# A change to a kernel

A Trainium2 kernel in raw Bass. Each change is traced through the code before it is run; then its result is given, and at the end why.

## The inputs

From the reference program:

~~~python
D_MODEL = 1024
BATCH = 1
SEQ = 256
DEPTH = 1
DEC_BATCH = 1
DEC_SEQ = 64
PAST_LEN = 128
CHUNK = 64
QBLOCK = 128
GLA_HEADS = 4
GLA_DK = D_MODEL // 8
GLA_DV = D_MODEL // 4
GLA_LOW_RANK = 16
GLA_TAU = 16.0
SB_HEADS = 16
SB_DH = D_MODEL // SB_HEADS
N_GROUPS = 4
EXPERTS_PER_GROUP = 8
N_EXPERTS = N_GROUPS * EXPERTS_PER_GROUP
TOP_K_IN_GROUP = 2
EXPERT_FF = D_MODEL // 2
DEEPNORM_ALPHA = (2.0 * DEPTH) ** 0.25
DEEPNORM_BETA = (8.0 * DEPTH) ** -0.25
LN_EPS = 1e-5
GLA_QK = GLA_HEADS * GLA_DK
GLA_V = GLA_HEADS * GLA_DV
SB_W = SB_HEADS * SB_DH
IN_SPLITS = (GLA_QK, GLA_QK, GLA_V, GLA_V, GLA_LOW_RANK, SB_W, SB_W, SB_W, D_MODEL, D_MODEL)
IN_WIDTH = sum(IN_SPLITS)
IN_OFFSETS = tuple(int(o) for o in np.cumsum(IN_SPLITS)[:-1])
kernel_name = "streaming_gla_stickbreak_hmoe"
~~~

The reference program's inputs, by name, type and shape:

~~~text
x_prompt: float32 [1, 256, 1024]
x_sample: float32 [1, 64, 1024]
cache_sb_k: float32 [1, 1, 128, 16, 64]
cache_sb_v: float32 [1, 1, 128, 16, 64]
state_gla: float32 [1, 1, 4, 128, 256]
c_prompt: float32 [1, 1024]
c_sample: float32 [1, 1024]
w_cond: float32 [1, 1024, 6144]
b_cond: float32 [1, 6144]
w_in: float32 [1, 1024, 8208]
w_gla_a2: float32 [1, 16, 512]
b_gla_a: float32 [1, 512]
gla_norm_g: float32 [1, 4, 256]
w_branch_a: float32 [1, 1024, 1024]
w_branch_b: float32 [1, 1024, 1024]
w_out: float32 [1, 1024, 1024]
ln1_g: float32 [1, 1024]
ln1_b: float32 [1, 1024]
w_group: float32 [1, 1024, 4]
b_group: float32 [1, 4]
w_router: float32 [1, 1024, 32]
b_router: float32 [1, 32]
w_exp_gate: float32 [1, 32, 1024, 512]
w_exp_up: float32 [1, 32, 1024, 512]
w_exp_down: float32 [1, 32, 512, 1024]
ln2_g: float32 [1, 1024]
ln2_b: float32 [1, 1024]
~~~

## The kernel

This version passes the check below. Parts that the changes do not touch are left out, as marked.

~~~python
from contextlib import ExitStack
import concourse.bass as bass
from concourse import mybir
F32 = mybir.dt.float32
F32R = mybir.dt.float32r
BF16 = mybir.dt.bfloat16
I32 = mybir.dt.int32
ALU = mybir.AluOpType
ACT = mybir.ActivationFunctionType
AXX = mybir.AxisListType.X
P = 128
D = 1024
KT = D // P
SEQ, DSEQ, PAST = 256, 64, 128
T = SEQ + DSEQ
TR = (128, 128, 64)
TC = (slice(0, 128), slice(128, 256), slice(256, 320))
GH, DK, DV = 4, 128, 256
SH, SD = 16, 64
# ... lines 20 to 23 left out
FT = FF // P
# ... lines 25 to 30 left out
SLOTS = 64
OVER = (2 * T) // SLOTS
ROUNDS = -(-T // SLOTS) - 1
CB = 512
CW = KT * CB
DENSE_RING = 2
HI_SLOT, COND_SLOT = 2, 3
RING = 9
LAST_ORDER = (0, 2, 1)
LEVELS = 8
# ... lines 41 to 61 left out
    def project(name, i, matrix, first, engine="act"):
# ... lines 63 to 99 left out
PROJ_BANKS = 3
PROJECTIONS = [n for n, g in enumerate(GROUPS) if g[0] not in EXTRA + ("lra", "out")]
# ... lines 102 to 105 left out
def build(nc, a, out):
    ctx = ExitStack()
    with ctx:
        def sb(name, shape, dt=F32, stack=ctx):
            return stack.enter_context(nc.sbuf_tensor(name, shape, dt))
        def sem(name):
            return ctx.enter_context(nc.semaphore(name))
        ident = sb("ident", [P, P])
# ... lines 114 to 131 left out
        total = sb("total", [P, GH])
        eps_col = sb("eps_col", [P, 1])
        stats = sb("stats", [P, 12, 12])
# ... lines 135 to 141 left out
        w_hi = sb("w_hi", [P, KT, CB], F32R, s0_)
        s0_.close()
# ... lines 144 to 154 stand in the diff
        s0 = sb("s0", [P, GH, DV], F32, s1)
# ... lines 156 to 163 stand in the diff
        h_hi = sb("h_hi", [P, KT, T], F32R, s1)
        on = sb("on", [P, 3, D], F32, s1)
        s1_ = ExitStack()
        h_lo1 = sb("h_lo1", [P, KT, T], F32R, s1_)
        s1_.close()
        obT = sb("obT", [P, KT, T], F32, s1)
        ckT = sb("ckT", [P, KT, P], F32, s1)
        cv = sb("cv", [P, D], F32, s1)
        s1_ = ExitStack()
        w_lo.append(sb("w_lo2", [P, KT, CB], F32R, s1_))
        s1_.close()
# ... lines 175 to 183 left out
        s1_.close()
        sp_ = [sb(f"sp{i}", [P, 512], F32, s1) for i in range(2)]
        wgt = [sb(f"wgt{i}", [P, 512], F32, s1) for i in range(2)]
        s1_ = ExitStack()
        w_lra_lo = sb("w_lra_lo", [P, KT, RANK], F32R, s1_)
        s1_.close()
        w_lra = sb("w_lra", [P, KT, RANK], F32, s1)
        crow = sb("crow", [P, P], F32, s1)
        lraT = ab[1][0:32, 0:T]
        wa2 = sp_[1][0:32, :]
        rows = ab[0][:, 0:P]
        xt = vb
# ... lines 196 to 206 stand in the diff
        m_hi = sb("m_hi", [P, KT, T], F32R, s2_)
        m_lo = sb("m_lo", [P, KT, T], F32R, s2_)
        s2_.close()
# ... lines 210 to 280 left out
        hbuf = nc.dram_tensor("expert_inputs", [2 * T, CB], F32, kind="Internal").ap()
        bank = [ctx.enter_context(nc.psum_tensor(f"bank{i}", [P, 512], F32)) for i in range(8)]
# ... lines 283 to 289 stand in the diff
            flag_ready xr_ps pick_ready plan_ps plan_ready gfr_ps gf_ready gates_stored attn_gate_in expert_gate_in onehot_ready
            first_ps first_in half_ps half_in xg_t xg_ready gu_ps gs_ready hrow_ready he_t he_ready down_ps ys_ready scattered0
# ... lines 292 to 294 left out
        S = {n: sem(n) for n in names}
        chunk_in = [sem(f"chunk_in{i}") for i in range(RING + 1)]
        class Chain:
            def __init__(self, eng, s):
                self.eng, self.s, self.n = eng, s, 0
            def add(self, ins):
                self.n += 1
                return ins.then_inc(self.s, 1)
# ... lines 303 to 316 left out
        SRC = {"cond": a["w_cond"][0], "in": a["w_in"][0], "ba": a["w_branch_a"][0], "bb": a["w_branch_b"][0],
# ... lines 318 to 327 left out
        def _(sp):
            def expert_chunk(e, q, slot):
                s = chunk_in[slot]
                dst = ring[slot]
                if q < 2:
                    w = (a["w_exp_gate"], a["w_exp_up"])[q][0]
                    src = w[bass.ds(e, 1)].rearrange("e (p k) n -> p (e k n)", k=KT)
                    sp.dma_start(dst[:, :], src).then_inc(s, 16)
                else:
                    src = a["w_exp_down"][0][bass.ds(e, 1)].rearrange("e (p f) n -> p (e f n)", f=FT)
                    sp.dma_start(dst[:, :], src).then_inc(s, 16)
# ... lines 339 to 353 left out
            for i in sorted(range(ND), key=turn):
# ... lines 355 to 358 left out
                if slot == COND_SLOT and len(before) == 1:
                    sp.wait_ge(S["go_ps"], 6)
                    sp.wait_ge(S["st_ready"], 4)
# ... lines 362 to 368 left out
                src = SRC[name].rearrange("(k p) n -> p k n", p=P)[:, :, c0:c0 + CB]
                dst = cond_slot if slot == COND_SLOT else ring[slot]
                sp.dma_start(dst[:, :].rearrange("p (k n) -> p k n", k=KT), src).then_inc(arrived(i)[0], 16)
# ... lines 372 to 389 left out
            for h, (freed_by, landed) in enumerate(((S["half_ps"], (S["half_in"],) * 2), (S["gu_ps"], chunk_in[0:2]))):
                sp.wait_ge(freed_by, 1)
                for q in range(2):
                    src = (a["w_exp_gate"], a["w_exp_up"])[q][0][3].rearrange("(p k) n -> p (k n)", k=KT)
# ... lines 394 to 434 left out
        def _(pool):
# ... lines 436 to 462 left out
            for n in range(1, LEVELS):
                size = 2 ** n
# ... lines 465 to 498 left out
            def rest(upto):
                while rests[0] < min(upto, len(PROJECTIONS)):
                    n = rests[0]
                    slot, c = DENSE[GROUPS[PROJECTIONS[n]][3]][2], slice((n % 4) * P, (n % 4 + 1) * P)
                    raw = ring[slot][:, :].rearrange("p (k n) -> p k n", k=KT)
                    pool.wait_ge(S["hi_ready"], n + 1)
                    pool.tensor_tensor(w_lo_of[slot][:, :, c], raw[:, :, c], w_hi[:, :, c].bitcast(F32), ALU.subtract)\
                        .then_inc(S["lo_ready"], 1)
                    rests[0] += 1
# ... lines 508 to 511 left out
            for k in range(1, KT, 2):
                pool.wait_ge(S["h_act"], k // 2 + 1)
                pool.tensor_tensor(h_lo1[:, k, :], htmp[k], h_hi[:, k, :].bitcast(F32), ALU.subtract)\
                    .then_inc(S["h_pool"], 1)
            second = PROJECTIONS.index(group_index("qb", 0))
# ... lines 517 to 532 stand in the diff
            pool.wait_ge(S["gla_stored"], 16 * 6)
            pool.dma_start(x1[:, 0:2, :], a["x_prompt"][0].rearrange("(t p) d -> p t d", p=P)).then_inc(S["x1_in"], 16)
            pool.dma_start(x1[0:64, 2, :], a["x_sample"][0]).then_inc(S["x1_in"], 16)
            rest(PROJECTIONS.index(group_index("ba", 0)) + 3)
            pool.dma_start(w_route[:, :, 0:NG], a["w_group"][0].rearrange("(k p) n -> p k n", p=P)).then_inc(S["x1_in"], 16)
            pool.dma_start(w_route[:, :, NG:NG + E], a["w_router"][0].rearrange("(k p) n -> p k n", p=P)).then_inc(S["x1_in"], 16)
            rest(PROJECTIONS.index(group_index("ba", 0)) + 4)
            pool.dma_start(b_route[:, 0:NG], a["b_group"][0].partition_broadcast(P)).then_inc(S["x1_in"], 16)
            pool.dma_start(b_route[:, NG:NG + E], a["b_router"][0].partition_broadcast(P)).then_inc(S["x1_in"], 16)
            rest(len(PROJECTIONS))
# ... lines 543 to 600 left out
            pool.memset(comb[2][SLOTS:P, 0:D], 0.0).then_inc(S["base_ready"], 1)
# ... lines 602 to 615 left out
        def _(act):
            ch = Chain(act, S["act_chain"])
            X = nc.scalar
# ... lines 619 to 627 left out
            def take(name, i):
                n = g[0]
                assert GROUPS[n][:2] == (name, i)
                src = bank[n % PROJ_BANKS]
                act.wait_ge(S["proj_ready"], n + 1)
                if name == "cr":
                    ins = X.activation(crow[:, :], src[:, 0:P], ACT.Copy)
                elif name == "ct":
                    ins = X.activation(mod[:, 4 * i:4 * i + 4, :], src[:, 0:P].rearrange("p (m c) -> p m c", c=32)[:, :, 0:2],
                                       ACT.Copy)
# ... lines 638 to 648 stand in the diff
                    ins = X.activation(vtmp[i % 2], src[:, 0:T], ACT.Copy)
# ... lines 650 to 656 stand in the diff
                ins.then_inc(S["taken_act"], 1)
                g[0] += 1
                if n in PROJECTIONS:
                    high(PROJECTIONS.index(n) + 3)
# ... lines 661 to 663 left out
            def deviation(i0, n):
                X.activation(rstd[:, i0:i0 + n], mv[:, i0:i0 + n, 1], ACT.Sqrt, bias=eps_col[:, 0:1])\
# ... lines 666 to 674 left out
            X.activation(w_lra_hi[:, :, :], w_lra[:, :, :], ACT.Copy).then_inc(S["lra_hi"], 1)
            def modulate(k):
                for g_, c in ((0, slice(0, SEQ)), (1, slice(SEQ, T))):
                    ch.add(X.activation(htmp[k][:, c], htmp[k][:, c], ACT.Identity, bias=mod[:, k, g_:g_ + 1],
                                        scale=mod[:, KT + k, g_:g_ + 1]))
                ch.done()
                X.activation(h_hi[:, k, :], htmp[k], ACT.Copy).then_inc(S["h_act"], 1)
            act.wait_ge(S["xt_ready"], 10)
# ... lines 683 to 689 left out
            act.dma_start(s0[:, :, :], a["state_gla"][0, 0].rearrange("h k v -> k h v")).then_inc(S["misc_in"], 16)
            def high(n):
# ... lines 692 to 699 left out
                X.activation(w_hi[:, :, c], raw[:, :, c], ACT.Copy).then_inc(S["hi_ready"], 1)
# ... lines 701 to 708 left out
            for t in range(3):
                act.wait_ge(S["xla_ps"], t + 1)
                ch.add(X.activation(la[0:TR[t], t, :], bank[3 + t][0:TR[t], :], ACT.Abs))
                if t < 2:
                    take("ka", t)
            ch.done()
            for t in range(3):
                ch.add(X.activation(la[0:TR[t], t, :], la[0:TR[t], t, :], ACT.Exp, scale=-1.0))
            ch.done()
            take("ka", 2)
            for t in range(3):
                X.activation(la[0:TR[t], t, :], la[0:TR[t], t, :], ACT.Ln, bias=1.0).then_inc(S["exp_ready"], 1)
            take("ka", 3)
            for i in range(KT):
                take("va", i)
# ... lines 724 to 731 stand in the diff
                extras()
                if i % 2 == 1 and i // 2 < LEVELS:
                    level_exp(i // 2 + 1)
# ... lines 735 to 743 stand in the diff
            act.dma_start(out["sb_v_sample"][0, 0].rearrange("s h d -> s (h d)"), vb[0:64, 2, :]).then_inc(S["gla_stored"], 16)
            for p in range(2):
                act.wait_ge(S["st_ready"], p + 1)
                act.dma_start(out["gla_state_prompt"][0, 0].rearrange("h k v -> k h v")[:, 2 * p:2 * p + 2, :],
                              sp_[p][:, :].rearrange("p (h v) -> p h v", h=2)).then_inc(S["gla_stored"], 16)
            for p in range(2):
                act.wait_ge(S["st_ready"], p + 3)
# ... lines 751 to 764 left out
            def soft_log():
                for b in ab:
                    X.activation(b[:, :], b[:, :], ACT.Ln, bias=1.0).then_inc(S["l_ready"], 1)
            def weights(h):
                act.wait_ge(S["rest_ready"], h + 1)
                X.activation(wgt[h % 2][:, :], bank[4 + h % 4][:, :], ACT.Exp).then_inc(S["w_ready"], 1)
            gates = [(n, i) for n in ("ga", "gta", "gtb") for i in range(8)]
            done = 0
            act.wait_ge(S["go_ps"], 6)
# ... lines 774 to 789 left out
            for j in range(KT):
                act.wait_ge(S["o_taken"], j + 1)
                X.activation(ob_hi[:, j, :], obT[:, j, :], ACT.Copy).then_inc(S["ob_hi_ready"], 1)
# ... lines 793 to 798 left out
            for j in range(KT):
# ... lines 800 to 802 left out
                X.activation(oa_hi[:, j, :], ga[:, j, :], ACT.Copy).then_inc(S["oa_hi_ready"], 1)
# ... lines 804 to 806 left out
            def high_out(q):
# ... lines 808 to 810 left out
                X.activation(hi, raw, ACT.Copy).then_inc(S["wo_hi"], 1)
            for j in range(KT):
# ... lines 813 to 819 left out
                X.activation(m_hi[:, j, :], gta[:, j, :], ACT.Copy).then_inc(S["m_hi_ready"], 1)
            high_out(7)
            def modulated(t, c):
                g_, m = t // 2, TR[t]
                act.wait_ge(S["norm_t"], 2 * t + c + 1)
                for j in range(4):
                    k = 4 * c + j
                    last = X.activation(h2T[:, k, TC[t]], bank[NORM_BANKS[t][c]][:, j * P:j * P + m], ACT.Identity,
                                        bias=mod[:, 24 + k, g_:g_ + 1], scale=mod[:, 32 + k, g_:g_ + 1])
                last.then_inc(S["h2_act"], 1)
            def modulated_rows(n):
                t, c = divmod(n, 2)
                act.wait_ge(S["hb_t"], n + 1)
                dst = hf[0:TR[t], t, :].rearrange("r (b p q) -> r p b q", b=2, q=4)[:, 64 * c:64 * c + 64]
# ... lines 834 to 856 left out
            X.activation(r4[1][:, :, :], r4[0][:, :, :], ACT.Exp).then_inc(S["ex_out"], 1)
            act.wait_ge(S["ex_in"], 2)
            X.activation(r1[:, 5, :], r1[:, 4, :], ACT.Exp).then_inc(S["ex_out"], 1)
            def silu(n, gs=gs):
                act.wait_ge(S["gu_ps"], n + 1)
                X.activation(gs[SLOTS:P, :], bank[1][0:SLOTS, :], ACT.Silu).then_inc(S["gs_ready"], 1)
            act.wait_ge(S["first_ps"], 1)
            X.activation(xrow[0][:, :], bank[2][:, :], ACT.Copy).then_inc(S["first_in"], 1)
# ... lines 865 to 871 left out
            for e in range(3 + (E - 7) // 3 * 3, E - 1):
                silu(e)
                if e + 2 in slot_rows:
                    act.wait_ge(S["slots_ps"], e + 5 - E)
                    X.activation(slot_rows[e + 2], bank[7][:, 0:T], ACT.Copy).then_inc(S["slots_ready"], 1)
                if e >= E - 4:
                    t = e - (E - 4)
                    X.activation(x1[0:TR[t], t, :], x1[0:TR[t], t, :], ACT.Copy, scale=ALPHA).then_inc(S["x1_scaled"], 1)
# ... lines 880 to 889 left out
            for i, t in enumerate(LAST_ORDER):
                act.wait_ge(S["nrm_sum"], 9 + i)
                deviation(t, 1)
                if i == 1:
                    act.wait_ge(S["shift_ready"], 1)
                    for c in range(2):
                        X.activation(x1[:, 0, c * CB:c * CB + CB], fin_bank(0, c), ACT.Identity, bias=shift[:, 0:1],
                                     scale=rstd[:, 0:1]).then_inc(S["normed_first"], 1)
            for t in (2, 0, 1):
                act.wait_ge(*((S["fin_ready"], LAST_ORDER.index(t)) if t else (S["fin_ready0"], 2)))
                dst = out["y_prompt"][0][t * P:t * P + P, :] if t < 2 else out["y_sample"][0]
                act.dma_start(dst, x1[0:TR[t], t, :]).then_inc(S["stored"], 16)
            act.wait_ge(S["stored"], 16 * 5)
        @block.tensor
        def _(pe):
# ... lines 905 to 915 left out
            nc.tensor.transpose(bank[7][:, 0:72], rows[0:72, :], ident[0:72, 0:72]).then_inc(S["cols_t"], 1)
# ... lines 917 to 923 left out
            def close(ins):
                g[0] += 1
                ins.then_inc(S["proj_ready"], 1)
# ... lines 927 to 929 left out
            def cond_rows(idle=0):
# ... lines 931 to 934 left out
                for k in range(KT):
                    for m in range(4):
                        last = mm(b[32 * m:32 * m + 32, 0:P], silu_c[:, k, :], w[:, k, m * P:m * P + P], start=(k == 0),
                                  stop=(k == KT - 1), skip_group_check=True)
                close(last)
            def cond_turn():
# ... lines 941 to 943 left out
                close(nc.tensor.transpose(b[:, 0:P], crow[:, :], ident[:, :]))
            def extras():
                while GROUPS[g[0]][0] in EXTRA:
                    name, i = GROUPS[g[0]][:2]
                    {"cr": cond_rows, "ct": cond_turn}.get(name, lambda: value_turn(name, i))()
# ... lines 949 to 957 stand in the diff
            pe.wait_ge(S["xn_ready"], 3)
            for k in range(KT):
                for t in range(2):
                    c = (k % 2) * SEQ + t * P
                    last = nc.tensor.transpose(bank[3 + k // 2][:, c:c + P], xn[:, t, k * P:k * P + P], ident[:, :])
                if k % 2:
                    last.then_inc(S["xn_t"], 1)
            for k in range(KT):
                c = (k % 2) * SEQ + (k // 2) * DSEQ
                last = nc.tensor.transpose(bank[7][:, c:c + DSEQ], xn[0:DSEQ, 2, k * P:k * P + P], ident[0:DSEQ, 0:DSEQ])
# ... lines 968 to 1007 left out
            for h in range(GH):
                b = bank[3 + h]
                hs = slice(h * DK, h * DK + DK)
                mm(b[:, 0:SEQ], la[:, 0, hs], tri_tau[:, :], start=True, stop=False, skip_group_check=True)
                mm(b[:, 128:SEQ], la[:, 1, hs], tri_tau[:, 0:P], start=False, stop=True, skip_group_check=True)
                mm(b[:, SEQ:T], la[0:64, 2, hs], tri_tau[0:64, 0:64], start=False, stop=True, skip_group_check=True)\
# ... lines 1014 to 1017 left out
            def level(n):
                lhs, rhs = (ka, qa) if n == 0 else (pd[n % 2], pd[n % 2])
                if n:
                    pe.wait_ge(S["pd_ready"], n)
                else:
# ... lines 1023 to 1038 stand in the diff
                extras()
            for i in range(24):
                second(i)
                if i % 2 == 0 and 1 <= i // 2 <= LEVELS + 1:
                    level(i // 2 - 1)
# ... lines 1044 to 1052 stand in the diff
                last = nc.tensor.transpose(bank[6 + j // 4][:, (j % 4) * P:(j % 4 + 1) * P],
                                           ck[j // 4][:, (j % 4) * P:(j % 4 + 1) * P], ident[:, :])
            last.then_inc(S["ck_t"], 1)
            pe.wait_ge(S["ket_ready"], 3)
            pe.wait_ge(S["ck_ready"], 2)
            for p in range(2):
                b = bank[6 + p]
                for h in (2 * p, 2 * p + 1):
                    c = slice((h % 2) * DV, (h % 2 + 1) * DV)
                    hv = slice(h * DV, h * DV + DV)
                    for t in range(2):
# ... lines 1064 to 1075 stand in the diff
                b = bank[5 + n % 3]
                if n == 1:
                    pe.wait_ge(S["st_ready"], 1)
                elif n == 2:
                    pe.wait_ge(S["st_ready"], 2)
                elif n >= 3:
                    pe.wait_ge(S["go_ready"], n - 2)
                for h in (2 * p, 2 * p + 1):
                    c = slice((h % 2) * DV, (h % 2 + 1) * DV)
                    hv = slice(h * DV, h * DV + DV)
                    if t == 0:
                        last = mm(b[:, c], acc[:, 0, h, :], va[:, 0, hv], start=True, stop=True)
                    elif t == 1:
# ... lines 1089 to 1096 stand in the diff
                if j < 2:
                    pe.wait_ge(S["go_ready"], 6)
                else:
                    pe.wait_ge(S["w_ready"], 2 * j - 2)
                for z, r in heads:
                    mm(z[:, :], ident_b[:, :], mask_sb[:, :], start=True, stop=False, skip_group_check=True)
                for z, r in heads:
                    mm(z[:, 0:256], kb[r, j, 0:128], qb[r, j, 0:256], start=False, stop=False, skip_group_check=True)
                for z, r in heads:
                    mm(z[:, 256:384], kb[r, j, 128:256], qb[r, j, 128:256], start=False, stop=False, skip_group_check=True)
                for z, r in heads:
                    mm(z[:, 384:448], ckT[r, j, :], qb[r, j, SEQ:T], start=False, stop=False, skip_group_check=True)
# ... lines 1109 to 1111 left out
            def rest(h):
                z, s = bank[4 + h % 4], (sp_hi[h % 2], sp_lo[h % 2])
                pe.wait_ge(S["sp_ready"], h + 1)
                for part in s:
                    mm(z[:, :], tri_r[:, :], part[:, :], start=False, stop=False, skip_group_check=True)
                for i, part in enumerate(s):
                    mm(z[:, 128:256], ones_r[:, :], part[:, 256:384], start=False, stop=False, skip_group_check=True)
                    last = mm(z[:, 384:448], ones_r[:, :], part[:, 448:512], start=False, stop=(i == 1), skip_group_check=True)
                last.then_inc(S["rest_ready"], 1)
            def attend(j):
                b = bank[3]
                heads = [(slice(64 * (h % 2), 64 * (h % 2) + 64), slice(h * SD, h * SD + SD), wgt[h % 2])
                         for h in (2 * j, 2 * j + 1)]
                pe.wait_ge(S["w_ready"], 2 * j + 2)
                if j == 0:
                    pe.wait_ge(S["st_ready"], 4)
# ... lines 1128 to 1298 left out
            def gate_up(n, s, turn, xg=xg, ks=range(KT)):
# ... lines 1300 to 1302 left out
                for k in ks:
                    for q in range(2):
                        last = mm(bank[1][64 * q:64 * q + 64, :], xg[:, k % 4, k // 4, :],
                                  ring[s + q][:, k * FF:k * FF + FF], start=(k == 0), stop=(k == KT - 1),
                                  skip_group_check=True)
# ... lines 1308 to 1361 left out
            def add_rows(e, t, start, stop):
                pe.wait_ge(S["ys_ready"], e + 1)
                pe.wait_ge(S["slots_ready"], e + 3 - E)
                for c in range(2):
                    half = slice(64 * c, 64 * c + 64)
                    last = mm(fin_bank(t, c), slot_rows[e][half, TC[t]], ystage[e % 3][half, :], start=start, stop=stop,
                              skip_group_check=True)
# ... lines 1369 to 1384 left out
            def add_base(t, stop):
# ... lines 1386 to 1388 left out
                for c in range(2):
                    last = mm(fin_bank(t, c), ident[:, 0:TR[t]], comb[t][:, c * CB:c * CB + CB], start=False, stop=stop,
                              skip_group_check=True)
# ... lines 1392 to 1401 left out
        def _(dve):
# ... lines 1403 to 1441 left out
                ch.done()
                V.tensor_scalar(mod[:, 32:40, :], mod[:, 32:40, :], 1.0, None, ALU.add).then_inc(S["mod_ready"], 1)
# ... lines 1444 to 1453 stand in the diff
                dve.wait_ge(S["taken_act"], taken_count(group_index("ct", 2 + j), "act"))
                ch.done()
                for first in (4 * j, KT + 4 * j):
                    ch.add(V.tensor_tensor(mod[:, first:first + 4, :], mod[:, first:first + 4, :],
                                           cols[:, 16 + first:20 + first].unsqueeze(2).to_broadcast([P, 4, 2]), ALU.add))
# ... lines 1459 to 1463 left out
                for k in (4 * j, 4 * j + 2):
                    for g_, c in ((0, slice(0, SEQ)), (1, slice(SEQ, T))):
                        ch.add(V.tensor_scalar(htmp[k][:, c], htmp[k][:, c], mod[:, KT + k, g_:g_ + 1],
                                               mod[:, k, g_:g_ + 1], ALU.mult, ALU.add))
                    ch.done()
                    ch.add(V.tensor_copy(h_hi[:, k, :], htmp[k]))
                    ch.done()
                    V.tensor_tensor(h_lo1[:, k, :], htmp[k], h_hi[:, k, :].bitcast(F32), ALU.subtract)\
                        .then_inc(S["h_dve"], 1)
            for t in range(3):
                n = TR[t]
                dve.wait_ge(S["exp_ready"], t + 1)
                V.scalar_tensor_tensor(out=la[0:n, t, :], in0=bank[3 + t][0:n, :], scalar=0.0, in1=la[0:n, t, :],
# ... lines 1477 to 1491 stand in the diff
                if n >= 3:
                    dve.wait_ge(S["lev_ps"], n - 1)
                V.tensor_tensor(dl, mid.to_broadcast(list(bl.shape)), bl, ALU.subtract)
                V.tensor_tensor(dr, br, mid.to_broadcast(list(br.shape)), ALU.subtract).then_inc(S["dec_ready"], 1)
            def decayed(n):
                dl, dr, _ = halves(pd[n % 2], n)
                dve.wait_ge(S["exp_ready"], 3 + n)
                V.tensor_tensor(dl, dl, halves(ka, n)[0], ALU.mult)
                V.tensor_tensor(dr, dr, halves(qa, n)[1], ALU.mult).then_inc(S["pd_ready"], 1)
            def masked(n):
                dve.wait_ge(S["lev_ps"], n + 1)
# ... lines 1503 to 1519 stand in the diff
            dve.wait_ge(S["taken_act"], taken_count(group_index("ka", 3), "act"))
            log_decay(1)
# ... lines 1522 to 1524 left out
            for n in range(2, LEVELS + 1):
                decayed(n)
                masked(n - 1)
                if n < LEVELS:
# ... lines 1529 to 1541 stand in the diff
            for p in range(2):
# ... lines 1543 to 1552 stand in the diff
                m = TR[t]
                dve.wait_ge(S["go_ps"], n + 1)
                V.tensor_copy(on[0:m, t, p * 512:p * 512 + 512], bank[5 + n % 3][0:m, :])
                for h in range(2):
                    ins = V.bn_stats(stats[0:m, 4 * t + 2 * p + h, 0:6], bank[5 + n % 3][0:m, h * DV:h * DV + DV])
                ins.then_inc(S["go_ready"], 1)
            V.tensor_copy(tri_r[:, :], neg_tri[:, :])
            V.tensor_copy(ones_r[:, :], neg_ones[:, :])
            V.tensor_copy(h_lo2[:, :, :], h_lo1[:, :, :]).then_inc(S["h_moved"], 1)
            dve.wait_ge(S["go_ready"], 6)
            ch.done()
            for i in range(12):
                m = TR[i // 4]
                ch.add(V.bn_aggr(mv[0:m, i, :], stats[0:m, i, 0:6]))
# ... lines 1567 to 1648 left out
            for j in range(KT):
                n = g0 + KT + j
                dve.wait_ge(S["proj_ready"], n + 1)
                ins = V.tensor_tensor(gta[:, j, :], bank[n % PROJ_BANKS][:, 0:T], gta[:, j, :], ALU.mult)
                ins.then_inc(S["taken_dve"], 1)
# ... lines 1654 to 1663 left out
            def residual(t, c):
# ... lines 1665 to 1672 left out
                if c:
                    ch.done()
                    V.bn_aggr(mv[0:m, t, :], stats[0:m, t, :]).then_inc(S["nrm_sum"], 1)
# ... lines 1676 to 1708 left out
            V.tensor_tensor(lg[:, 0:2, :], bank[0][:, 0:80].rearrange("p (t n) -> p t n", t=2)[:, :, 0:NG + E],
                            b_route[:, :].unsqueeze(1).to_broadcast([P, 2, NG + E]), ALU.add).then_inc(S["lg_ready"], 1)
# ... lines 1711 to 1754 left out
            def one_hots(n, e, shift, turn):
# ... lines 1756 to 1761 left out
                src = pos[:, :, bass.ds(e, 1)].rearrange("p t e -> p (t e)")
                if shift is None:
                    V.tensor_copy(pcol[:, :], src).then_inc(S["pcol_ready"], 1)
                else:
                    V.tensor_scalar(pcol[:, :], src, shift, None, ALU.subtract).then_inc(S["pcol_ready"], 1)
# ... lines 1767 to 1792 left out
            def gated(n, gs=gs):
                dve.wait_ge(S["gs_ready"], n + 1)
                V.tensor_tensor(gs[0:SLOTS, :], gs[SLOTS:P, :], bank[1][SLOTS:P, :], ALU.mult).then_inc(S["hrow_ready"], 1)
            def turned(n):
                dve.wait_ge(S["he_t"], n + 1)
                V.tensor_copy(he[:, :, :].rearrange("p f s -> p (f s)"), bank[6][:, 0:FT * SLOTS]).then_inc(S["he_ready"], 1)
# ... lines 1799 to 1884 left out
            def final_stats(i, t):
# ... lines 1886 to 1890 left out
                V.bn_aggr(mv[0:m, t, :], stats[0:m, t, :]).then_inc(S["nrm_sum"], 1)
# ... lines 1892 to 1933 left out
~~~

## The check

Each version is built for the chip and then run in the instruction-level simulator with its race detector on. The run must end, and the outputs must be finite and agree with the reference within bounds. A version can fail by a data race, a semaphore race, a deadlock, NaN or inf, wrong values, a read of memory that it has not written, or a refusal by the build. The simulator fills memory that was never written with NaN and refuses most reads of bytes that still belong to an earlier tile.

## Change 1, to the kernel above

~~~diff
--- before.py
+++ after.py
@@ -144,11 +144,11 @@
         ring = [sb(f"ring{i}", [P, CW]) for i in range(DENSE_RING + 1)]
         s1 = ExitStack()
         levels = sb("levels", [P, LEVELS, P], F32, s1)
-        qa = sb("qa", [P, GH, T], F32, s1)
-        ka = sb("ka", [P, GH, T], F32, s1)
+        qa = sb("qa", [P, GH * T], F32, s1)
+        ka = sb("ka", [P, GH * T], F32, s1)
         la = sb("la", [P, 3, 512], F32, s1)
-        pd = [sb(f"pd{i}", [P, GH, T], F32, s1) for i in range(2)]
-        bt = sb("bt", [P, GH, T], F32, s1)
+        pd = [sb(f"pd{i}", [P, GH * T], F32, s1) for i in range(2)]
+        bt = sb("bt", [P, GH * T], F32, s1)
         va = sb("va", [P, 3, D], F32, s1)
         acc = sb("acc", [P, 3, GH, P], F32, s1)
         cross = sb("cross", [P, GH, P], F32, s1)
@@ -156,8 +156,7 @@
         s1_ = ExitStack()
         w_lra_hi = sb("w_lra_hi", [P, KT, RANK], F32R, s1_)
         s1_.close()
-        mtmp = sb("mtmp", [P, 2, 512], F32, s1)
-        mtmp_s = sb("mtmp_s", [DSEQ, GH, DSEQ], F32, s1)
+        sb("unused_levels", [P, 1280], F32, s1)
         s1_ = ExitStack()
         out_lo = [sb(f"out_lo{i}", [P, KT, CB], F32R, s1_) for i in range(2)]
         s1_.close()
@@ -196,11 +195,18 @@
         xn = on
         ck = wgt
         ke = pd[0]
-        htmp = [pd[k % 2][:, k // 2, :] for k in range(KT)]
+        xh = [x[:, :].rearrange("p (i t) -> p i t", i=GH) for x in pd]
+        htmp = [xh[k % 2][:, k // 2, :] for k in range(KT)]
+        def prompt(x):
+            return x[:, 0:GH * SEQ].rearrange("p (h t) -> p h t", h=GH)
+        def sample(x):
+            return x[:, GH * SEQ:GH * T].rearrange("p (h t) -> p h t", h=GH)
+        def keys(x, pair):
+            return x[:, GH * SEQ + pair * P:GH * SEQ + pair * P + P]
         vtmp = [sp_[0][:, 0:T], ab[0][:, 0:T]]
         ob_hi, ob_lo = h_hi, h_lo1
         ket = la
-        iota_i = bt[:, 0, 0:SLOTS].bitcast(I32)
+        iota_i = bt[:, 0:SLOTS].bitcast(I32)
         s1.close()
         s2 = ExitStack()
         s2_ = ExitStack()
@@ -283,7 +289,7 @@
         names = """const_ready rows_in x_in lra_in misc_in vecs_in x1_in cols_t silu_ready mod_ready xn_ready xn_t xt_ready
             h_dve h_act h_pool hi_ready lo_ready lra_hi lra_lo h_moved ob_hi_ready ob_lo_ready cond_in
             proj_ready taken_act taken_dve xla_ps la_ready b_ps b_ready dec_ready exp_ready pd_ready lev_ps
-            lev_taken lev_added kd_ready ke_ready ke_t ket_ready st_ps st_ready qe_ready go_ps go_ready ck_t
+            lev_taken kd_ready ke_ready ke_t ket_ready st_ps st_ready qe_ready go_ps go_ready ck_t
             ck_ready z_ready l_ready sp_ready rest_ready w_ready o_ready o_taken kb_t kb_tok on_ready on_t
             wo_hi wo_lo oa_ready oa_hi_ready oa_lo_ready sig_ready m_ready m_hi_ready m_lo_ready norm_ready
             norm_t hf_out gathered0 gathered1 gathered2 sidx_ready h2_dve h2_act lg_ps lg_ready ex_in ex_out rank_in rank_ps rep_in count_ps hb_t hb_ready
@@ -517,16 +523,6 @@
             rest(second)
             pool.wait_ge(S["proj_ready"], group_index("va", 3) + 1)
             pool.memset(kb[:, :, T:T + 64], 0.0)
-            for n in range(1, LEVELS):
-                rest(second + 2 * n + 5)
-                pool.wait_ge(S["lev_taken"], n + 1)
-                if n < LEVELS - 1:
-                    pool.tensor_tensor(acc[0:64, 2, :, 0:64], acc[0:64, 2, :, 0:64],
-                                       mtmp_s[:, :, :], ALU.add)
-                for t in range(2):
-                    last = pool.tensor_tensor(acc[:, t, :, :], acc[:, t, :, :],
-                                              mtmp[:, t, :].rearrange("p (h t) -> p h t", h=GH), ALU.add)
-                last.then_inc(S["lev_added"], 1)
             rest(PROJECTIONS.index(group_index("bb", 0)) + 3)
             pool.wait_ge(S["o_ready"], KT)
             pool.wait_ge(S["kb_t"], 6)
@@ -638,11 +634,13 @@
                 elif name == "lra":
                     ins = X.activation(lraT[0:RANK, :], src[0:RANK, 0:T], ACT.Copy)
                 elif name == "qa":
-                    ins = X.activation(qa[:, i, :], src[:, 0:T], ACT.Copy, scale=DK ** -0.5)
+                    X.activation(prompt(qa)[:, i, :], src[:, 0:SEQ], ACT.Copy, scale=DK ** -0.5)
+                    ins = X.activation(sample(qa)[:, i, :], src[:, SEQ:T], ACT.Copy, scale=DK ** -0.5)
                 elif name == "qb":
                     ins = X.activation(qb[:, i, :], src[:, 0:T], ACT.Copy, scale=SD ** -0.5)
                 elif name == "ka":
-                    ins = X.activation(ka[:, i, :], src[:, 0:T], ACT.Copy)
+                    X.activation(prompt(ka)[:, i, :], src[:, 0:SEQ], ACT.Copy)
+                    ins = X.activation(sample(ka)[:, i, :], src[:, SEQ:T], ACT.Copy)
                 elif name == "kb":
                     ins = X.activation(kb[:, i, 0:T], src[:, 0:T], ACT.Copy)
                 elif name in ("va", "vb"):
@@ -650,7 +648,8 @@
                 elif name in ("vat", "vbt"):
                     dst = va if name == "vat" else vb
                     X.activation(dst[:, 0:2, i * P:i * P + P], src[:, 0:2 * P].rearrange("p (t d) -> p t d", t=2), ACT.Copy)
-                    ins = X.activation(dst[0:64, 2, i * P:i * P + P], src[0:64, 2 * P:3 * P], ACT.Copy)
+                    r = slice(64, P) if name == "vat" and i // 2 % 2 else slice(0, 64)
+                    ins = X.activation(dst[r, 2, i * P:i * P + P], src[r, 2 * P:3 * P], ACT.Copy)
                 else:
                     dst = {"ga": ga, "gta": gta, "gtb": gtb}[name]
                     ins = X.activation(dst[:, i, :], src[:, 0:T], ACT.Copy)
@@ -724,8 +723,8 @@
                 extras()
             def level_exp(n):
                 act.wait_ge(S["dec_ready"], n)
-                c = T if n < 7 else SEQ
-                X.activation(pd[n % 2][:, :, 0:c], pd[n % 2][:, :, 0:c], ACT.Exp).then_inc(S["exp_ready"], 1)
+                c = GH * (T if n < 7 else SEQ)
+                X.activation(pd[n % 2][:, 0:c], pd[n % 2][:, 0:c], ACT.Exp).then_inc(S["exp_ready"], 1)
             second = [("qb", i) for i in range(8)] + [("kb", i) for i in range(8)] + [("vb", i) for i in range(8)]
             for i, (name, j) in enumerate(second):
                 take(name, j)
@@ -735,9 +734,11 @@
                 if i == 19:
                     act.wait_ge(S["lev_ps"], LEVELS + 1)
                     for h in range(GH):
-                        X.activation(pd[0][:, h, 0:SEQ], bt[:, h, 0:SEQ], ACT.Exp, scale=-1.0, bias=bt[:, h, SEQ - 1:SEQ])
-                        X.activation(pd[0][:, h, SEQ:T], bt[:, h, SEQ:T], ACT.Exp, scale=-1.0, bias=bt[:, h, T - 1:T])
-                        last = X.activation(pd[1][:, h, 0:DSEQ], bt[:, h, SEQ:T], ACT.Exp)
+                        for part in (prompt, sample):
+                            b = part(bt)[:, h, :]
+                            n = SEQ if part is prompt else DSEQ
+                            X.activation(part(ke)[:, h, :], b, ACT.Exp, scale=-1.0, bias=b[:, n - 1:n])
+                    last = X.activation(sample(pd[1]), sample(bt), ACT.Exp)
                     last.then_inc(S["kd_ready"], 1)
             act.wait_ge(S["taken_act"], taken_count(group_index("vbt", 7), "act"))
             act.dma_start(out["sb_v_prompt"][0, 0].rearrange("(t p) h d -> p t (h d)", p=P), vb[:, 0:2, :]).then_inc(S["gla_stored"], 16)
@@ -949,9 +950,11 @@
             def value_turn(name, i):
                 pe.wait_ge(S["taken_act"], taken_count(group_index(name[:2], i), "act"))
                 b = free_bank()
-                for t in range(3):
-                    last = nc.tensor.transpose(b[0:TR[t], t * P:t * P + P], vtmp[i % 2][:, TC[t]], ident[:, :])
-                close(last)
+                for t in range(2):
+                    nc.tensor.transpose(b[:, t * P:t * P + P], vtmp[i % 2][:, TC[t]], ident[:, :])
+                high = name == "vat" and i // 2 % 2
+                close(nc.tensor.transpose(b[0:P if high else DSEQ, 2 * P:3 * P], vtmp[i % 2][:, T - P if high else SEQ:T],
+                                          ident[:, :]))
             pe.wait_ge(S["silu_ready"], 1)
             cond_rows()
             cond_turn()
@@ -1023,16 +1026,19 @@
                     pe.wait_ge(S["b_ready"], 1)
                 if n == LEVELS:
                     for h in range(GH):
-                        last = mm(bank[6][:, h * P:h * P + P], lhs[:, h, TC[0]], rhs[:, h, TC[1]], start=True, stop=True)
+                        last = mm(bank[6][:, h * P:h * P + P], prompt(lhs)[:, h, TC[0]], prompt(rhs)[:, h, TC[1]], start=True, stop=True)
                     last.then_inc(S["lev_ps"], 1)
                     return
                 if n:
                     pe.wait_ge(S["lev_taken"], n)
                 for h in range(GH):
                     for t in range(2):
-                        last = mm(bank[3 + t][:, h * P:h * P + P], lhs[:, h, TC[t]], rhs[:, h, TC[t]], start=True, stop=True)
-                    if n < 7:
-                        last = mm(bank[5][0:64, h * 64:h * 64 + 64], lhs[:, h, SEQ:T], rhs[:, h, SEQ:T], start=True, stop=True)
+                        last = mm(bank[3 + t][:, h * P:h * P + P], prompt(lhs)[:, h, TC[t]], prompt(rhs)[:, h, TC[t]],
+                                  start=True, stop=True)
+                if n < 7:
+                    for p in range(2):
+                        last = mm(bank[5][:, p * P:p * P + P], keys(lhs, p), keys(rhs, p),
+                                  start=True, stop=True)
                 last.then_inc(S["lev_ps"], 1)
             def second(i):
                 feat(h_hi, h_lo1)
@@ -1044,9 +1050,9 @@
             pe.wait_ge(S["ke_ready"], 1)
             pe.wait_ge(S["lev_taken"], LEVELS + 1)
             for t in range(3):
-                n = TR[t]
-                for h in range(GH):
-                    last = nc.tensor.transpose(bank[3 + t][0:n, h * P:h * P + P], ke[:, h, TC[t]], ident[:, :])
+                for h in range(GH if t < 2 else 2):
+                    last = nc.tensor.transpose(bank[3 + t][:, h * P:h * P + P],
+                                               prompt(ke)[:, h, TC[t]] if t < 2 else keys(ke, h), ident[:, :])
                 last.then_inc(S["ke_t"], 1)
             pe.wait_ge(S["misc_in"], 64)
             for j in range(KT):
@@ -1064,12 +1070,11 @@
                         last = mm(b[:, c], ket[:, t, h * DK:h * DK + DK], va[:, t, hv], start=(t == 0), stop=(t == 1))
                 last.then_inc(S["st_ps"], 1)
             for p in range(2):
-                b = bank[3 + p]
                 for h in (2 * p, 2 * p + 1):
-                    c = slice((h % 2) * DV, (h % 2 + 1) * DV)
-                    last = mm(b[:, c], ket[0:64, 2, h * DK:h * DK + DK], va[0:64, 2, h * DV:h * DV + DV], start=True, stop=True)
+                    r = slice(64 * (h % 2), 64 * (h % 2) + 64)
+                    last = mm(bank[3 + h % 2][:, p * DV:p * DV + DV], ket[r, 2, p * DK:p * DK + DK], va[r, 2, h * DV:h * DV + DV],
+                              start=True, stop=True, skip_group_check=True)
                 last.then_inc(S["st_ps"], 1)
-            pe.wait_ge(S["lev_added"], LEVELS - 1)
             pe.wait_ge(S["qe_ready"], 1)
             for n in range(6):
                 t, p = divmod(n, 2)
@@ -1089,8 +1094,9 @@
                         mm(b[:, c], cross[:, h, :], va[:, 0, hv], start=True, stop=False)
                         last = mm(b[:, c], acc[:, 1, h, :], va[:, 1, hv], start=False, stop=True)
                     else:
-                        mm(b[0:64, c], acc[0:64, 2, h, 0:64], va[0:64, 2, hv], start=True, stop=False)
-                        last = mm(b[0:64, c], pd[1][:, h, 0:DSEQ], s0[:, h, :], start=False, stop=True)
+                        r = slice(64 * (h % 2), 64 * (h % 2) + 64)
+                        mm(b[0:64, c], acc[r, 2, h // 2, 0:64], va[r, 2, hv], start=True, stop=False)
+                        last = mm(b[0:64, c], sample(pd[1])[:, h, :], s0[:, h, :], start=False, stop=True)
                 last.then_inc(S["go_ps"], 1)
             def scores(j):
                 heads = [(bank[4 + h % 4], slice(64 * (h % 2), 64 * (h % 2) + 64)) for h in (2 * j, 2 * j + 1)]
@@ -1444,10 +1450,10 @@
             for i in range(4):
                 dve.wait_ge(S["xn_t"], i + 1)
                 for r in range(2):
-                    V.tensor_copy(pd[r][:, i, 0:SEQ], bank[3 + i][:, r * SEQ:r * SEQ + SEQ]).then_inc(S["xt_ready"], 1)
+                    V.tensor_copy(xh[r][:, i, 0:SEQ], bank[3 + i][:, r * SEQ:r * SEQ + SEQ]).then_inc(S["xt_ready"], 1)
             dve.wait_ge(S["xn_t"], 5)
             for r in range(2):
-                V.tensor_copy(pd[r][:, :, SEQ:T], bank[7][:, r * SEQ:r * SEQ + SEQ].rearrange("p (i c) -> p i c", i=4))\
+                V.tensor_copy(xh[r][:, :, SEQ:T], bank[7][:, r * SEQ:r * SEQ + SEQ].rearrange("p (i c) -> p i c", i=4))\
                     .then_inc(S["xt_ready"], 1)
             dve.wait_ge(S["xt_ready"], 10)
             for j in range(2):
@@ -1477,15 +1483,13 @@
                                        op0=ALU.min, op1=ALU.subtract).then_inc(S["la_ready"], 1)
             dve.wait_ge(S["b_ps"], GH)
             for h in range(GH):
-                last = V.tensor_copy(bt[:, h, :], bank[3 + h][:, 0:T])
+                V.tensor_copy(prompt(bt)[:, h, :], bank[3 + h][:, 0:SEQ])
+                last = V.tensor_copy(sample(bt)[:, h, :], bank[3 + h][:, SEQ:T])
             last.then_inc(S["b_ready"], 1)
             def halves(t, n):
                 size = 2 ** n
-                if n < 7:
-                    v = t[:, :, :].rearrange("p h t -> p (h t)").rearrange("p (b c) -> p b c", c=size)
-                    return v[:, :, 0:size // 2], v[:, :, size // 2:size], v[:, :, size // 2 - 1:size // 2]
-                v = t[:, :, 0:SEQ].rearrange("p h (b c) -> p h b c", c=size)
-                return v[:, :, :, 0:size // 2], v[:, :, :, size // 2:size], v[:, :, :, size // 2 - 1:size // 2]
+                v = t[:, 0:GH * (T if n < 7 else SEQ)].rearrange("p (b c) -> p b c", c=min(size, SEQ))
+                return v[:, :, 0:size // 2], v[:, :, size // 2:size], v[:, :, size // 2 - 1:size // 2]
             def log_decay(n):
                 bl, br, mid = halves(bt, n)
                 dl, dr, _ = halves(pd[n % 2], n)
@@ -1503,17 +1507,21 @@
                 if n == LEVELS:
                     V.tensor_copy(cross[:, :, :].rearrange("p h t -> p (h t)"), bank[6][:, :]).then_inc(S["lev_taken"], 1)
                     return
-                if n >= 2:
-                    dve.wait_ge(S["lev_added"], n - 1)
-                mask = levels[:, n, :].unsqueeze(1)
                 for t in range(2):
-                    dst = acc[:, t, :, :] if n == 0 else mtmp[:, t, :].rearrange("p (h t) -> p h t", h=GH)
-                    last = V.tensor_tensor(dst, bank[3 + t][:, :].rearrange("p (h t) -> p h t", h=GH),
-                                           mask.to_broadcast([P, GH, P]), ALU.mult)
+                    ps = bank[3 + t][:, :].rearrange("p (h t) -> p h t", h=GH)
+                    if n == 0:
+                        last = V.tensor_tensor(acc[:, t, :, :], ps, levels[:, 0, :].unsqueeze(1).to_broadcast([P, GH, P]), ALU.mult)
+                    else:
+                        last = V.copy_predicated(acc[:, t, :, :],
+                                                 levels[:, n, :].bitcast(I32).unsqueeze(1).to_broadcast([P, GH, P]), ps)
                 if n < 7:
-                    dst = acc[0:64, 2, :, 0:64] if n == 0 else mtmp_s[:, :, :]
-                    last = V.tensor_tensor(dst, bank[5][0:64, 0:256].rearrange("p (h t) -> p h t", h=GH),
-                                           levels[0:64, n, 0:64].unsqueeze(1).to_broadcast([64, GH, 64]), ALU.mult)
+                    for r in (slice(0, 64), slice(64, P)):
+                        ps = bank[5][r, 0:2 * P].rearrange("p (h t) -> p h t", h=2)[:, :, r]
+                        if n == 0:
+                            last = V.tensor_tensor(acc[r, 2, 0:2, 0:64], ps, levels[r, 0, r].unsqueeze(1).to_broadcast([64, 2, 64]), ALU.mult)
+                        else:
+                            last = V.copy_predicated(acc[r, 2, 0:2, 0:64],
+                                                     levels[r, n, r].bitcast(I32).unsqueeze(1).to_broadcast([64, 2, 64]), ps)
                 last.then_inc(S["lev_taken"], 1)
             dve.wait_ge(S["const_ready"], 2)
             dve.wait_ge(S["b_ready"], 1)
@@ -1529,13 +1537,14 @@
                     log_decay(n + 1)
             masked(LEVELS)
             dve.wait_ge(S["kd_ready"], 1)
-            V.tensor_tensor(ke[:, :, :], ke[:, :, :], ka[:, :, :], ALU.mult).then_inc(S["ke_ready"], 1)
-            ch.add(V.tensor_copy(total[:, :], pd[1][:, :, DSEQ - 1]))
+            V.tensor_tensor(ke[:, :], ke[:, :], ka[:, :], ALU.mult).then_inc(S["ke_ready"], 1)
+            ch.add(V.tensor_copy(total[:, :], sample(pd[1])[:, :, DSEQ - 1]))
             ch.done()
-            V.tensor_tensor(pd[1][:, :, 0:DSEQ], pd[1][:, :, 0:DSEQ], qa[:, :, SEQ:T], ALU.mult).then_inc(S["qe_ready"], 1)
+            V.tensor_tensor(sample(pd[1]), sample(pd[1]), sample(qa), ALU.mult).then_inc(S["qe_ready"], 1)
             for t in range(3):
                 dve.wait_ge(S["ke_t"], t + 1)
-                V.tensor_copy(ket[0:TR[t], t, :], bank[3 + t][0:TR[t], :]).then_inc(S["ket_ready"], 1)
+                n = GH * DK if t < 2 else 2 * DK
+                V.tensor_copy(ket[:, t, 0:n], bank[3 + t][:, 0:n]).then_inc(S["ket_ready"], 1)
             dve.wait_ge(S["ck_t"], 1)
             for c in range(2):
                 V.tensor_copy(ckT[:, 4 * c:4 * c + 4, :].rearrange("p k s -> p (k s)"), bank[6 + c][:, :]).then_inc(S["ck_ready"], 1)
@@ -1543,10 +1552,10 @@
                 dve.wait_ge(S["st_ps"], p + 1)
                 V.tensor_copy(sp_[p][:, :], bank[6 + p][:, :]).then_inc(S["st_ready"], 1)
             for p in range(2):
-                dve.wait_ge(S["st_ps"], 3 + p)
+                dve.wait_ge(S["st_ps"], 4)
                 for h in (2 * p, 2 * p + 1):
                     last = V.scalar_tensor_tensor(out=ab[p][:, (h % 2) * DV:(h % 2 + 1) * DV], in0=s0[:, h, :], scalar=total[:, h:h + 1],
-                                                  in1=bank[3 + p][:, (h % 2) * DV:(h % 2 + 1) * DV], op0=ALU.mult, op1=ALU.add)
+                                                  in1=bank[3 + h % 2][:, p * DV:p * DV + DV], op0=ALU.mult, op1=ALU.add)
                 last.then_inc(S["st_ready"], 1)
             for n in range(6):
                 t, p = divmod(n, 2)
~~~

### Trace

1. Hunks in order.
- Buffers: `qa`, `ka`, `pd`, `bt` become flat `[P, 1280]`. `mtmp` and `mtmp_s` become `unused_levels`.
- Views: `xh`, `prompt` (columns 0:1024), `sample` (1024:1280), `keys` (128 sample columns, two heads); `iota_i`.
- `lev_added` goes, with the Pool add loop.
- ACT: `qa`/`ka` evacuations are split, `vat` sample rows go to 64:128 for odd heads, and `level_exp` and the `i == 19` block change.
- PE: `value_turn`, `level`, `ke` transposes (bank 5), sample state (banks 3, 4), `go` for t=2.
- DVE: `xh` copies, `bt` copy, `halves`, `masked` with `copy_predicated`, `ke`/`total`/`qe`, `ket` copy, state evacuation.

2. Space. The flat tensors hold 4*320 = 1280 floats, as before. `mtmp` held 2*512 = 1024 and `mtmp_s` 4*64 = 256, reserved on all partitions, so 1280, equal to `unused_levels`. Offsets of `out_lo` and everything after do not move.

3. `xh[r]` views 1280 columns as 4 x 320, so `htmp[k]` names the same bytes as the old `pd[k % 2][:, k // 2, :]`. The copies `xh[r][:, i, 0:SEQ]` and `xh[r][:, :, SEQ:T]` fill all 320 columns of each i. Nothing differs there.

4. Layout in `halves`. n=1: 1280/2 = 640 blocks. n=6: 20 blocks of 64, 16 in the prompt and 4 that are exactly the sample heads. n=7: 1024/128 = 8 blocks, two per head. n=8: `min(256, 256)`, 4 blocks, one per head. No block crosses a head. `level_exp` uses 1280 columns for n<7 and 1024 otherwise, which matches. At n=8 the cross product takes `TC[0]` and `TC[1]` of `prompt`, as before.

5. Do split evacuations lose a signal? `qa` now issues two activations, and only the second carries `taken_act`. The Trainium skill's PSUM page gives ScalarE and VectorE strict FIFO queues, and an attached increment fires on completion of its own instruction. The `vat` pair has the same form, and the count per `take` stays one. `b_ready` likewise sits on the last of eight DVE copies.

6. Value rows. For i=0, `high` is false: `vtmp[:, 256:320]` goes to `b[0:64, 256:384]`. For i=2, `high` is 1: `vtmp[:, 192:320]` goes to `b[0:128, 256:384]`, so tokens 256..319 land in rows 64..127. `take` then reads `src[64:128, 256:384]` into `va[64:128, 2, 256:384]`, head 1. For i=7, head 3, high again. For "vbt" the `name == "vat"` test gives rows 0:64. The readers use `va[r, 2, hv]` with r from `h % 2`, and i//2 is the head, so the written rows match.

7. Sample scores. p=0: `keys` gives columns 1024:1152, heads 0 and 1; out is `bank[5][:, 0:128]`. The diagonal blocks are head 0 at rows 0:64, columns 0:64, and head 1 at rows 64:128, columns 64:128. `masked` views 256 columns as 2 x 128 and takes `[:, :, r]`, giving `[64, 2, 64]`, placed in `acc[r, 2, 0:2, 0:64]`. The `go` reads `acc[r, 2, h // 2, 0:64]`: head 3 is rows 64:128, slot 1. Correct. `levels[r, n, r]` is the lower diagonal block; for n at most 6 the blocks have at most 64 tokens, so that block repeats the upper one.

8. Does `copy_predicated` give the old sum? n=0 writes all of each block by product, zero off the diagonal. Each later level formerly added `mask * ps`. Pairs first separated at level n are disjoint between levels, so replacing a zero under the mask equals adding. 1.0 as int32 bits is nonzero, 0.0 is zero. Most of the lines that build `levels` (in the gaps 436 to 462 and 465 to 498) are left out.

9. Operand legality. Shapes are `[P, 4, 128]` three times, or `[64, 2, 64]` three times. One input is PSUM and the mask is SBUF, starting at partition 0 or 64, the same as the output. The VectorE page's refusal of `CopyPredicated` concerns SBUF inputs with different start partitions; only one input is in SBUF here, and `acc`, if counted, starts equally. The page does not say whether an int32 mask is required; the bitcast supplies one.

10. Is `acc` ordered between levels now that `lev_added` is gone? `masked(n-1)` ends with `lev_taken` = n. PE `level(n)` waits `lev_taken` n, then raises `lev_ps` to n+1, and `masked(n)` waits that. Trips: n=1 waits 1, then 2; n=4 waits 4, then 5; n=7 waits 7, then 8. Both updates are on the strict-FIFO DVE, and each level's increment is on its last instruction.

11. Removed waits. Pool lost `lev_taken` waits; `acc` and `mtmp` are no longer Pool's. DVE lost its `lev_added` wait, which guarded `mtmp`. PE lost `lev_added` before `go`; it still has `pe.wait_ge(S["lev_taken"], LEVELS + 1)`, and `masked` runs for 0..8, nine increments. Could Pool's `rest` now run too early over an alias? Each still waits `hi_ready` n+1, and ACT's `high(n)` follows `take` of n-3. ACT stops at second 19 for `lev_ps` 9. The placement of `w_lo` against these tensors is partly left out; printed lines show no overlap with `acc` or `levels`.

12. Key decay. At i=19, after `lev_ps` 9, both parts of `ke` are written for every head, 1280 columns in all, with bias `b[:, n-1:n]`, n = 256 or 64. `sample(pd[1])` is exp of `sample(bt)`; level 7's read of `pd[1]` is over by then. `total` takes column 63 of each head, and `ch.done()` precedes the in-place `qe` product.

13. `ket`. For t=2 two full transposes fill `bank[5][:, 0:256]`; the DVE copies 256 columns on 128 partitions. Head h is at rows of `h % 2`, columns `p * DK`. The read `ket[r, 2, p*DK:...]` agrees.

14. Sample state banks. h=0 bank 3 columns 0:256, h=1 bank 4 columns 0:256, h=2 bank 3 columns 256:512, h=3 bank 4. The PSUM page warns of different row tiles in one bank; here rows 0:64 always use bank 3 and rows 64:128 bank 4. A later start clears bits, not data, and each group is a single matmul. DVE reading bank 3 while h=2 is written would collide, but both trips wait `st_ps` 4, and increments total 2+2 = 4. The earlier contents are released by `ket_ready` 3.

15. `go` for t=2, n=4, bank 6: head 0 (K rows 0:64), full K=128, head 1 (rows 64:128), full K=128, all into one bank. Can the two half tiles run together? A full-height matmul sits between them and shares row groups with each, so the two are not neighbours. `scores` also adds row-64 tiles after a full matmul in one bank. Output is `b[0:64]`, 64 columns of stationary, and each half closes before the next opens.

16. Weighing. No certain fault was found. The riskiest new access is the predicated merge into `acc`, ordered by `pe.wait_ge(S["lev_taken"], n)` and `dve.wait_ge(S["lev_ps"], n + 1)`; next is the mixed row tiles of step 15. Left over are the unseen mask construction and the builder's view of `copy_predicated`. The forecast is a pass.

Verdict before the run: it passes the check (chance of passing: 84 in 100).

### Result

The version failed with a data race.

~~~text
PsumBankConflict: PSUM bank conflict (core 0): PE WRITE(bank6) and the earlier PE WRITE(bank6) both use PSUM bank 6, partitions 0-31, and nothing orders them: the earlier instruction is PE instruction #1355 and engine PE is only synchronized with PE instructions through #1346. PSUM collision: two Tensor Engine matmuls from different row tiles (stationary operands at SBUF partitions 0 and 64, tiling mode 64x64) write the same PSUM bank quadrant (partitions 0-63 and 0-63) without ordering. The PE array runs different row tiles of one tiling mode concurrently; on trn2 this is NRT error 1004 (PSUM_COLLISION) at 4 or more fp32 columns per matmul and silently wrong sums at 1-2 columns.
Prior Instruction I-3301 :  PE Matmult wait:S[go_ready]>=2 out=[dt.float32@bank6_set:[[512, 64], [1, 256]]] in=[dt.float32@va_set+2048:[[3072, 64], [1, 256]], dt.float32@acc_set+1024:[[1536, 64], [1, 64]]] start_tensor_calc=True stop_tensor_calc=False tile_size=(64, 64) tile_position=(0, 0) 
Current Instruction I-3303 :  PE Matmult out=[dt.float32@bank6_set+256:[[512, 64], [1, 256]]] in=[dt.float32@va_set+198912:[[3072, 64], [1, 256]], dt.float32@acc_set+99328:[[1536, 64], [1, 64]]] start_tensor_calc=True stop_tensor_calc=False tile_size=(64, 64) tile_position=(64, 0) 
~~~

## Trying a fix

The message pairs I-3301 (the earlier one, PE #1355, after `go_ready` >= 2) with I-3303, both writing bank 6. In the `go` loop that is n=4, t=2, p=0. I-3301 reads `acc` and `va` rows 0:64 for head 0; I-3303 reads rows 64:128 for head 1. The change's `r = slice(64 * (h % 2), 64 * (h % 2) + 64)` created the second row tile. Step 15 saw the pair but trusted the full-height matmul between them, which supplies no ordering that the check accepts; PE is synchronized only through #1346. The odd head's first write needs a completion wait. n=5 repeats the slip in bank 7 with heads 2 and 3. A semaphore on the even head's closing matmul serves both; the sample state already splits parities over banks 3 and 4.

~~~diff
--- before.py
+++ after.py
@@ -290,5 +290,5 @@
             h_dve h_act h_pool hi_ready lo_ready lra_hi lra_lo h_moved ob_hi_ready ob_lo_ready cond_in
             proj_ready taken_act taken_dve xla_ps la_ready b_ps b_ready dec_ready exp_ready pd_ready lev_ps
-            lev_taken kd_ready ke_ready ke_t ket_ready st_ps st_ready qe_ready go_ps go_ready ck_t
+            lev_taken row_turn kd_ready ke_ready ke_t ket_ready st_ps st_ready qe_ready go_ps go_ready ck_t
             ck_ready z_ready l_ready sp_ready rest_ready w_ready o_ready o_taken kb_t kb_tok on_ready on_t
             wo_hi wo_lo oa_ready oa_hi_ready oa_lo_ready sig_ready m_ready m_hi_ready m_lo_ready norm_ready
@@ -1096,6 +1096,10 @@
                     else:
                         r = slice(64 * (h % 2), 64 * (h % 2) + 64)
+                        if h % 2:
+                            pe.wait_ge(S["row_turn"], p + 1)
                         mm(b[0:64, c], acc[r, 2, h // 2, 0:64], va[r, 2, hv], start=True, stop=False)
                         last = mm(b[0:64, c], sample(pd[1])[:, h, :], s0[:, h, :], start=False, stop=True)
+                        if h % 2 == 0:
+                            last.then_inc(S["row_turn"], 1)
                 last.then_inc(S["go_ps"], 1)
             def scores(j):
~~~

Matmuls complete in order, so the even head's last increment covers its row-0 write before the row-64 write starts. Counts are 1 at n=4 and 2 at n=5, and each increment precedes its wait in PE order, so no deadlock follows. `go_ps` still receives six increments. `row_turn` takes the place of the removed `lev_added`, so the semaphore total equals the original's. What remains is a hidden later fault, chiefly wrong values from `copy_predicated` or its mask. Chance of passing: 86 in 100.

The patched version passed the check.

The run confirms that a completion wait between the even and odd heads satisfies the check for n=4 and n=5, with the values within bounds; the patched version was not run on a chip. It cures the fault by ordering the two row tiles. It gives up any overlap between the even head's last matmul and the odd head's first, and keeps the whole change. The n=5 wait was not tested alone.

## Why change 1 failed

The Trainium skill's PSUM page gives the rule that decides the case: different row tiles must not write the same PSUM bank and quadrant at the same time, and software has to synchronise them. Before the change every head used `acc[0:64, 2, h, 0:64]`, so the only half-height row tile in these steps was the one at rows 0:64.

The page records error 1004 for such pairs. Whether a chip would be harmed by this sequence, with its full-height matmul between the two, is unclear and was not run.

The trace in hindsight. Step 15 went wrong. It found the exact pair, head 0 at rows 0:64 and head 1 at rows 64:128 in bank 6, then closed it with "A full-height matmul sits between them and shares row groups with each, so the two are not neighbours." Position in the queue is not the synchronisation that the PSUM page asks of software, and the check did not accept it.

Its support from `scores` also fails. There the bank is `bank[4 + h % 4]` and the rows follow `h % 2`, so in those score matmuls banks 4 and 6 see half tiles only at partitions 0:64, and banks 5 and 7 only at 64:128. A full matmul is mixed with one kind of half tile, never with both.

Step 14 had already read a safe pattern, `bank[3 + h % 2]`, which gives each row tile its own bank. Setting that beside `b[0:64, c]` with both values of `r` would have shown the difference before the run. Step 16 ranked the place second but still forecast a pass.

To carry over. When a change makes matmuls of fewer than 128 rows read their operands at different start partitions, for example 0 and 64, list for each PSUM bank and quadrant every row tile that writes it. Between different row tiles of one tiling mode, require a completion wait or an explicit drain, distinct banks or distinct quadrants, and do not count a full-height matmul in between as ordering.
